# A change to a kernel

A Trainium2 kernel in raw Bass. Each change is traced through the code before it is run; then its result is given, and at the end why.

## The inputs

From the reference program:

~~~python
D_MODEL = 1024
BATCH = 1
SEQ = 512
DEPTH = 2
GRID_W = 64
Q_BLOCK = 128
ROPE_THETA = 10000.0
EPS = 1e-6
GQA_HEADS = 8
GQA_KV_HEADS = 2
GQA_GROUP = GQA_HEADS // GQA_KV_HEADS
GQA_HEAD_DIM = 64
GQA_WIDTH = GQA_HEADS * GQA_HEAD_DIM
GQA_KV_WIDTH = GQA_KV_HEADS * GQA_HEAD_DIM
MLA_HEADS = 8
MLA_Q_RANK = 256
MLA_KV_RANK = 128
MLA_NOPE_DIM = 64
MLA_ROPE_DIM = 32
MLA_V_DIM = 64
MLA_QK_DIM = MLA_NOPE_DIM + MLA_ROPE_DIM
MLA_WIDTH = MLA_HEADS * MLA_V_DIM
MIX_WIDTH = GQA_WIDTH + MLA_WIDTH
IN_SIZES = (GQA_WIDTH, GQA_KV_WIDTH, GQA_KV_WIDTH, MLA_Q_RANK, MLA_KV_RANK + MLA_ROPE_DIM)
IN_WIDTH = sum(IN_SIZES)
IN_OFFSETS = tuple(int(v) for v in np.cumsum(IN_SIZES)[:-1])
MEM_TOKENS = 256
MEM_HEADS = 4
MEM_HEAD_DIM = 128
MEM_WIDTH = MEM_HEADS * MEM_HEAD_DIM
N_EXPERTS = 16
EXPERT_FF = 512
EC_CAPACITY_FACTOR = 2
CHUNK = 64
D_MIX = D_MODEL
A_WIDTH = D_MIX // 4
A_HEADS = 4
A_HEAD_DIM = A_WIDTH // A_HEADS
A_BLOCK = 128
POOL_WINDOWS = (2, 4, 8, 16)
def setup_inputs(seed=0):
    out = dict(first_inputs(seed))
    for name, value in second_inputs(seed + 1).items():
        if name != "x":
            out[name + "_2"] = value
    return out
def setup_inputs(seed=0):
    import zlib
    import numpy as np
    out = dict(_drawn_inputs(seed))
    spreads = {}
    factors = {'ln_mem': 7.04, 'ln_mem_kv': 4.555, 'a_vnorm_g_2': 4.468, 'conv_b_2': 2.714}
    for name, (base, spread) in spreads.items():
        noise = np.random.default_rng([zlib.crc32(name.encode()), seed]).standard_normal(out[name].shape)
        drawn = base * np.exp(spread * noise) if base else spread * noise
        out[name] = __import__('jax').numpy.asarray(drawn.astype(out[name].dtype))
    for name, factor in factors.items():
        out[name] = (out[name] * factor).astype(out[name].dtype)
    return out
~~~

## The kernel

This version passes the check below. Parts that the changes do not touch are left out, as marked.

~~~python
from contextlib import ExitStack
import concourse.bass as bass
from concourse import mybir
F32 = mybir.dt.float32
F32R = mybir.dt.float32r
ALU = mybir.AluOpType
ACT = mybir.ActivationFunctionType
AX = mybir.AxisListType
EPS = 1e-6
KB = 1024
NT = 4
D = 1024
NSTAGE = 6
NW = 3
LAG = 5
NS = 39
N1 = 13
V1 = dict(ln_mix=(0, 8), ln_mem=(8, 8), ln_mem_kv=(16, 8), ln_ffn=(24, 8), qn=(32, 1), kn=(33, 1),
          mla_q=(34, 2), mla_kv=(36, 1), on=(37, 8))
NV1 = 45
V2 = dict(norm1=(0, 8), a_vnorm=(8, 2), b_scale=(10, 2), c_norm=(12, 4), norm2=(16, 8),
          conv_w=(24, 132), conv_b=(156, 44))
NV2 = 200
# ... lines 24 to 30 stand in the diff
    def __init__(self, sem, step=1):
        self.sem, self.step, self.n, self.val, self.strict = sem, step, 0, {}, False
    def mark(self, *keys):
        self.n += self.step
        for k in keys:
            self.val[k] = self.n
        return self.sem, self.step
    def point(self, *key):
        self.val[key] = self.n
    def at(self, *key):
        assert not self.strict or key in self.val, key
        return self.sem, self.val.get(key, 0)
    def free(self, b, n):
        return self.sem, self.val.get(("free", b, n), 0)
class Queue:
    def __init__(self, eng):
        self.eng, self.seen = eng, {}
    def wait_ge(self, sem, value):
        if self.seen.get(id(sem), 0) < value:
            self.eng.wait_ge(sem, value)
            self.seen[id(sem)] = value
class Dry:
    def same(self, *a, **k):
        return self
    matmul = transpose = activation = tensor_tensor = tensor_scalar = scalar_tensor_tensor = same
    tensor_copy = tensor_reduce = reciprocal = max = match_replace = tensor_tensor_scan = same
# ... lines 57 to 63 stand in the diff
OSQ = {4: 0, 0: 1, 1: 2, 2: 3, 3: 2, 5: 3, 6: 2, 7: 3}
OSQ_PAST = {3: 1, 5: 2, 6: 3, 7: 5}
OSQ_ADD = {1: 0, 2: 0, 3: 0, 5: 4, 6: 4}
OSQ_SUM = {3: (0, 3), 6: (4, 6), 7: (7, None)}
def place(i):
    if N1 <= i < N1 + 3:
        return NS + i - N1
    return i if i < N1 else (i - 3) % NS
class Order:
    def __init__(self):
# ... lines 74 to 76 left out
        self.cur = self.loaded = self.split = 0
        self.limit = NCH
# ... lines 79 to 82 left out
    def do(self, *step):
        self.steps.append(step)
    def take(self):
        b = min((b for b in self.banks if not b["held"]), key=lambda b: b["since"])
        b["held"] = True
        b["n"] += 1
        return b["i"], b["n"] - 1
    def drop(self, u):
        b = self.banks[u[0]]
        assert b["held"] and b["n"] - 1 == u[1]
        self.turn += 1
        b["held"], b["since"] = False, self.turn
# ... lines 95 to 104 left out
    def load(self, after=None):
        i = self.loaded
        if i >= min(NCH, self.limit):
            return
        self.loaded += 1
        self.do("load", i, after)
    def route_split(self, l):
        i = self.split
        assert i >= NW and i - NW in self.rel
        while self.loaded <= i:
            self.load()
        self.split += 1
        self.do("wroute", l, i)
        self.load()
    def do_split(self):
        i = self.split
        if i in ROUTE:
            return False
        if i >= min(NCH, self.limit) or (i >= NW and i - NW not in self.rel):
            return False
        while self.loaded <= i:
            self.load()
        self.split += 1
        if i in KROPE:
            self.do("wkrope", KROPE.index(i), i)
            self.load()
# ... lines 131 to 136 left out
        self.load()
        return True
    def half_split(self, l, h):
        i = self.split
        self.do("wlo_half", l, i, h)
        if h:
            self.split += 1
            self.load()
# ... lines 145 to 148 left out
    def chunk(self, ahead=2):
        i = self.cur
        self.cur += 1
# ... lines 152 to 156 left out
    def fm(self, src, ns, N=512):
        i = self.chunk()
        u = self.take()
        self.do("fm", i, u, src, N)
# ... lines 161 to 164 left out
    def tm(self, src, K, ntile, out, before={}):
        us = [self.take() for _ in range(ntile)]
        for c in range(K // 2):
            if c in before:
                before[c]()
            i = self.chunk()
            for m in range(ntile):
                if (c, m) in before:
                    before[c, m]()
                last = c == K // 2 - 1
                self.do("tm", i, us[m], src, c, m, last, m == ntile - 1)
                if last:
                    out(m, us[m], i)
            self.rel.add(i)
# ... lines 179 to 183 left out
    def om(self, src, K, h, out, before={}):
# ... lines 185 to 197 left out
    def residual(self, ns):
        def go(f, u, key):
            self.do("add", (ns,), f, u, key)
# ... lines 201 to 211 left out
    def scale(self, ns, between=lambda: None):
        if ns == 6:
            self.do("nstat6", self.u6)
            self.drop(self.u6)
        elif ns:
            u = self.take()
            self.do("nstat", ns, u)
            self.drop(u)
        between()
        for part in ((0, 1) if ns == 6 else (0,)):
            u = self.take()
            self.do("nturn", ns, u, part)
            self.drop(u)
    def head(self, ns, s, scaled=True):
# ... lines 226 to 238 left out
        self.scale(ns, third)
# ... lines 240 to 306 left out
    def att_sums(self, l, p):
# ... lines 308 to 312 left out
        def sums():
# ... lines 314 to 316 left out
            self.do("osum", l, p, u)
# ... lines 318 to 335 left out
    def mixer(self, l):
# ... lines 337 to 339 left out
        ns = 3 * l
# ... lines 341 to 440 left out
        self.attention("mix", l, 8, 2, 512, between)
        self.do("point", "attended", l)
        self.do("mem_load", l)
        def rows():
            self.tick()
            self.do("mem_rows", l)
        self.om(("y", l), 8, 0, self.residual(3 * l + 1), {(0, 1): self.tick, 1: self.tick, (1, 2): rows, 3: self.flush})
        self.om(("y", l), 8, 1, self.residual(3 * l + 1),
                {c: lambda c=c: self.feat(("memkv", l), 2, 4 * c - 4) for c in (1, 2)})
# ... lines 450 to 473 stand in the diff
            self.do("mem_q", l, j, u, i)
            self.drop(u)
        def scores(d):
            u = self.take()
            self.do("mscores", l, d, u)
            self.drop(u)
        def turn_p(d):
            u = self.take()
            self.do("mturn", l, d, u)
# ... lines 483 to 494 left out
        scores(1)
        share(0)
        share(1)
        query(2)
        turn_p(0)
        scores(2)
        turn_p(1)
        scores(3)
        share(2)
# ... lines 504 to 510 stand in the diff
        turn_p(3)
        scores(5)
        values(0)
        share(4)
        share(5)
        values(1)
        scores(6)
        turn_p(4)
        scores(7)
        self.do("point", "scored", l)
        for i in range(26, 29):
            self.do("eload", l, i, ("scored",))
# ... lines 523 to 528 left out
        def last():
            values(3)
            self.do("point", "mem_done", l)
            for i in range(29, 34):
                self.do("eload", l, i, ("mem_done",))
        self.om(("mo", l), 4, 0, self.residual(3 * l + 2), {(0, 1): lambda: turn_p(6), (0, 2): both, (0, 3): last})
        self.om(("mo", l), 4, 1, self.residual(3 * l + 2), {(1, 0): lambda: self.route_split(l)})
        assert self.split == self.limit
        for j in range(NSTAGE):
            self.do("eload", l, 3 + j, ("split", self.limit - NSTAGE + j))
        self.do("point", "mem_out", l)
        for j in range(34, 38):
            self.do("eload", l, j, ("mem_out",))
    def moe(self, l):
        self.do("point", "moe", l)
        n = 192
        self.eload, self.ecur = NS + 3, 0
        def used(i):
            if place(i) >= NS:
                return
            if self.eload < n:
                self.do("eload", l, self.eload, ("chunk", i))
                self.eload += 1
            elif 3 <= place(i) < 3 + NSTAGE:
                self.limit = NCH
                self.load(("echunk", l, i))
# ... lines 555 to 557 left out
        assert self.split == self.cur == self.limit
        self.do("point", "router", l)
        u2 = self.take()
        self.do("nstat", 3 * l + 2, u2)
        self.drop(u2)
        for j in range(16, 22):
            self.do("eload", l, j, ("router",))
# ... lines 565 to 575 left out
                self.drop(u)
                if half:
                    self.do("xstore", l, m)
            del parts[:k]
        xtok(1)
        self.do("exp", l)
        xtok(3)
        u = self.take()
        self.do("softmax1", l, u)
        xtok(len(parts))
# ... lines 586 to 591 stand in the diff
        self.drop(u2)
        u2 = self.take()
        self.do("count", l, u2)
        self.drop(u2)
        def choose(j):
            self.do("select", l, j)
            u = self.take()
            self.do("gate", l, j, u)
            self.drop(u)
            if j < 2:
# ... lines 602 to 663 left out
        self.do("eload", l, 41, ("fetched",))
# ... lines 665 to 691 left out
    def mixer2(self, l):
        s = ("mix2", l)
        self.do("point", "mixer2", l)
        ns = 6 + 2 * l
# ... lines 696 to 740 left out
        def intra(p, keys, then):
            for j in keys:
# ... lines 743 to 778 left out
        def vout(m, u, i):
# ... lines 780 to 786 left out
        self.tm(s, 8, NT, vout, {c: lambda c=c: between(c) for c in range(4)})
# ... lines 788 to 815 left out
    def ffn(self, l):
        s = ("ffn", l)
        ns = 7 + 2 * l
# ... lines 819 to 867 left out
        self.tm(("inner", l), 22, NT, close(0), {2 * m + 2: lambda m=m: turn(m) for m in range(NT)})
        self.tm(("inner", l), 22, NT, close(1))
        self.do("final", NT - 1)
    def whole(self):
        self.do("start")
        for _ in range(NSTAGE):
            self.load()
# ... lines 875 to 908 left out
        assert self.cur == NCH
# ... lines 910 to 914 left out
class Layout:
    def __init__(self, nc, ps, dram):
        self.ps, self.dram = ps, dram
        n = [0]
        def at(name, off, shape, dt=F32):
            n[0] += 1
            return nc.alloc_sbuf_tensor_at(f"{name}_{n[0]}", shape, dt, offset=B0 + off)
        def A(name, off, shape, dt=F32):
            return at(name, OA + off, shape, dt)
# ... lines 924 to 966 left out
        self.stage = [at(f"stage{i}", OST + 4 * KB * i, [128, 1024]) for i in range(NSTAGE)]
# ... lines 968 to 1001 left out
        self.kT = A("kT", 24 * KB, [128, 4, 256])
# ... lines 1003 to 1011 left out
        self.eT = [self.eT] * 6 + [at("hT6", OH + 8 * KB, [128, 4, 128]), self.eT]
        self.Yh = at("Yh", OH + 12 * KB, [128, 1024], F32R)
        self.row = at("row", OH + 28 * KB, [128, 8, 64])
        self.SelT = at("SelT", OH + 30 * KB, [128, 512], F32R)
        self.Sel = T("Sel", 4 * KB, [128, 4, 256], F32R)
        self.Yl = T("Yl", 4 * KB, [128, 1024], F32R)
        self.th = T("th", 8 * KB, [128, 512])
        early = [A(f"ws{i}", (64 + 4 * i) * KB, [128, 1024]) for i in range(6)]
        wa = [A(f"wa{i}", 4 * i * KB, [128, 1024]) for i in range(16)]
        wr = [at(f"wr{i}", OWH + 4 * KB * i, [128, 1024]) for i in range(6)]
# ... lines 1022 to 1029 stand in the diff
        self.upto = T("upto", 4 * KB, [128, 128])
        self.ones = T("ones", 4 * KB + 512, [128, 128])
        self.mask = T("mask", 5 * KB, [128, 4, 16])
        self.aff = T("aff", 10 * KB, [128, 4, 16])
        self.posT = T("posT", 10 * KB + 256, [128, 4, 16])
        self.lg = T("lg", 10 * KB + 512, [128, 4, 16])
        self.affr = T("affr", 10 * KB + 768, [128, 4, 8, 8], F32R)
        self.m8 = T("m8", 11 * KB + 768, [16, 8])
        self.lgT = T("lgT", 6 * KB, [128, 512])
        self.Ar = [[A(f"Ar{i}_{j}", 5 * KB * i + 2 * (0, 1024, 1792, 2304)[j], [128, 512 - 128 * j]) for j in range(4)]
# ... lines 1040 to 1064 left out
        for l in range(2):
# ... lines 1066 to 1069 left out
            self.acts["memkv", l] = acts_of(self.mTh, self.mTl, 8)
            self.acts["y", l] = acts_of(self.ygh, self.ygl, 4) + acts_of(self.y1h, self.y1l, 4)
            self.acts["inner", l] = acts_of(self.inh, self.inl, 22)
    def pair(self, kind, l, p, h):
        if kind == "mem":
            return [(self.qT[:, p, :], self.kT[:, p, :])], lambda kt: self.mV[:, kt, 128 * p:128 * p + 128]
# ... lines 1076 to 1080 left out
    def expert(self, l, i):
        wg, wu, wd = self.dram["wg"], self.dram["wu"], self.dram["wd"]
# ... lines 1083 to 1102 left out
VEC0 = {"mix": "ln_mix", "memkv": "ln_mem_kv", "mem": "ln_mem", "moe": "ln_ffn"}
# ... lines 1104 to 1106 left out
def gain(M, s, l, k):
    if (s, l) == ("mix2", 0):
        return M.lng1[:, k:k + 1]
    if s in VEC0:
        c = l * NV1 + V1[VEC0[s]][0] + k
    else:
        c = 2 * NV1 + l * NV2 + V2[{"mix2": "norm1", "ffn": "norm2"}[s]][0] + k
    return M.vecs[:, c:c + 1]
def vec1(M, l, n, k=0):
    c = l * NV1 + V1[n][0] + k
    return M.vecs[:, c:c + 1]
def vec2(M, l, n, k=0):
# ... lines 1119 to 1125 left out
def pe_program(eng, S, M, steps):
    q, pe = Queue(eng), eng
    def claim(u):
        b, n = u
        if n:
            q.wait_ge(*S.act.free(b, n - 1))
            q.wait_ge(*S.dve.free(b, n - 1))
        return M.ps[b]
# ... lines 1134 to 1145 left out
    for name, *a in steps:
# ... lines 1147 to 1193 left out
        elif name == "nstat":
# ... lines 1195 to 1204 left out
            t.then_inc(*S.pe.mark(("nstat", ns)))
        elif name == "nturn":
# ... lines 1207 to 1216 left out
            t.then_inc(*S.pe.mark(("nturn", ns, part)))
        elif name == "fm":
            i, u, src, N = a
            q.wait_ge(*S.whi.at("w", i))
            q.wait_ge(*S.wlo.at("w", i))
            o = claim(u)[:, 0:N]
# ... lines 1223 to 1275 left out
        elif name == "tm":
# ... lines 1277 to 1288 left out
            if last and lastm:
                t.then_inc(*S.pe.mark(("tm", i, m), ("w", i)))
            elif last:
                t.then_inc(*S.pe.mark(("tm", i, m)))
# ... lines 1293 to 1381 left out
            kind, l, n, u = a
            o = claim(u)
            Pr = M.Pr[kind][n % 4]
            q.wait_ge(*S.act.at("exp", kind, l, n))
            for kt in range(NKEY[kind] // 128):
                t = pe.transpose(o[:, kt * 128:(kt + 1) * 128], Pr[:, kt * 128:(kt + 1) * 128], M.ident)
            t.then_inc(*S.pe.mark(("turn_p", kind, l, n)))
        elif name == "mscores":
            l, d, u = a
# ... lines 1391 to 1397 stand in the diff
            t.then_inc(*S.pe.mark(("mscores", l, d)))
        elif name == "mturn":
            l, d, u = a
            o = claim(u)
            q.wait_ge(*S.dve.at("mshare", l, d))
            for kt in range(2):
                for i in range(2):
                    c = kt * 256 + i * 128
                    t = pe.transpose(o[:, c:c + 128], M.Pr["mem"][d % 2][:, i, kt * 128:(kt + 1) * 128], M.ident)
# ... lines 1407 to 1439 left out
        elif name == "osum":
# ... lines 1441 to 1452 left out
            t.then_inc(*S.pe.mark(("osum", l, p)))
# ... lines 1454 to 1456 left out
            q.wait_ge(*S.act.at("lgT", l))
            q.wait_ge(*S.dve.at("gsum"))
            for m in range(NT):
                t = pe.matmul(o[:, m * 16:(m + 1) * 16], M.lgT[:, m * 128:(m + 1) * 128], M.gsum[:, :], start=True, stop=True)
            t.then_inc(*S.pe.mark(("lg_turn", l)))
        elif name == "softmax1":
            l, u = a
            o = claim(u)
            q.wait_ge(*S.dve.at("aff", l))
# ... lines 1466 to 1475 stand in the diff
            for m in range(NT):
                t = pe.transpose(o[:, m * 16:(m + 1) * 16], M.work[:, m * 128:(m + 1) * 128], M.ident[0:16, 0:16])
            t.then_inc(*S.pe.mark(("work_turn", l)))
        elif name == "count":
            l, u = a
            o = claim(u)
            mask = M.mask[:, :, :].rearrange("p m e -> p (m e)")
            q.wait_ge(*S.dve.at("upto", l))
            q.wait_ge(*S.pool.at("ones", l))
# ... lines 1485 to 1531 left out
        elif name == "expert1":
# ... lines 1533 to 1536 left out
            for e in range(2):
                q.wait_ge(*S.slot[place(c + e)].at("e", l, c + e))
                w.append(M.slots[l][place(c + e)])
# ... lines 1540 to 1557 left out
        elif name == "expert2":
            l, j, k, hs, Y, c = a
            w = []
            for e in range(2):
                q.wait_ge(*S.slot[place(c + e)].at("e", l, c + e))
                w.append(M.slots[l][place(c + e)])
# ... lines 1564 to 1642 left out
def act_program(eng, S, M, steps):
    q, ac = Queue(eng), eng
    def copy(o, i, *keys, f=ACT.Copy, **kw):
        return ac.activation(o, i, f, **kw).then_inc(*S.act.mark(*keys))
    for name, *a in steps:
        if name == "point":
            S.act.point("point", *a)
        elif name == "start":
            ac.dma_start(M.c0[:, :], M.dram["c0"]).then_inc(*S.c0.mark(("c0",)))
# ... lines 1652 to 1654 left out
        elif name == "x_sq":
            m, = a
            q.wait_ge(*S.x_in[m].at("x_in"))
            ac.activation(M.xsq[:, m, :], M.xn[:, m, :], ACT.Square, scale=1.0 / 32.0,
# ... lines 1659 to 1664 left out
        elif name == "prep":
# ... lines 1666 to 1668 left out
            if src[0] != "moe":
                q.wait_ge(*S.vec.at("vec"))
                copy(M.acts[src][k][0], M.x[:, k, :], ("hi", src, k), scale=gain(M, *src, k))
            if ns == 0:
                continue
            if k > 1:
                q.wait_ge(*(S.pe if ns == 6 else S.pool).at("nacc", ns, k - 2 if ns == 6 else max(k - 2, 1)))
            copy(M.nsq[k % 2][:, :], M.x[:, k, :], ("nsq", ns, k), f=ACT.Square)
        elif name == "nturn":
            ns, u, part = a
            q.wait_ge(*S.pe.at("nturn", ns, part))
            copy((M.R0 if part else M.R[ns])[:, :], M.ps[u[0]][:, :], ("R", ns, part), ("free",) + u)
        elif name == "whi":
            i, = a
# ... lines 1683 to 1690 stand in the diff
        elif name == "whi_half":
            l, i, h = a
            c = slice(512 * h, 512 * h + 512)
            q.wait_ge(*S.stage[i % NSTAGE].at("load", i))
            q.wait_ge(*S.pe.at("w", i - NW))
            ac.activation(M.whi[i % NW][:, c], M.stage[i % NSTAGE][:, c], ACT.Copy).then_inc(*S.whi.mark(("w", i, h), ("w", i)))
        elif name == "feat":
            (s, l), us, ntile, k0 = a
            N = ntile * 128
            q.wait_ge(*S.pe.at("point", "attended", l))
            q.wait_ge(*S.dve.at("point", "attended", l))
            q.wait_ge(*S.pool.at("point", "attended", l))
# ... lines 1703 to 1708 stand in the diff
            b = M.ps[u[0]]
            ac.activation(b[:, :], M.xt[:, m, h * 512:(h + 1) * 512], ACT.Square, scale=1.0 / 32.0,
                          accum_out=M.st[:, 4 * h + m:4 * h + m + 1]).then_inc(
                *S.act.mark(("ss", 10, m, h), ("free",) + u))
        elif name == "final":
            m, = a
            q.wait_ge(*S.pool.at("scale", 10, m))
            q.wait_ge(*S.dve.at("closed", m))
            q.wait_ge(*S.pe.at("point", "closing", m))
            copy(M.xn[:, m, 0:512], M.xt[:, m, 0:512], ("final", m), scale=M.st[:, 8 + m:9 + m])
# ... lines 1719 to 1742 left out
        elif name == "head_hi":
# ... lines 1744 to 1748 left out
            else:
                copy(M.qs[2 * int(tile[1]) + g][r, :], M.raw[SLOT[tile]][r, :], ("qh", l, tile, g), ("heads", l, tile, g),
                     scale=64 ** -0.5)
# ... lines 1752 to 1759 left out
        elif name == "mq":
            l, h, u, i0, i1 = a
            q.wait_ge(*S.pe.at("mq", l, h))
            copy(M.mq[0:64, h, :], M.ps[u[0]][0:64, :], ("mq", l, h), ("free",) + u, scale=96 ** -0.5)
# ... lines 1764 to 1851 left out
        elif name == "mem_rows":
            l, = a
            for m in range(2):
                q.wait_ge(*S.mem_in[m].at("mem", l))
                ac.activation(M.mj[:, m, :], M.mx[:, m, :], ACT.Square, scale=1.0 / 32.0,
                              accum_out=M.st[:, 12 + m:13 + m]).then_inc(*S.act.mark(("mj", l, m)))
        elif name == "mem_k":
# ... lines 1859 to 1861 left out
            copy(M.kT[:, j, :], M.ps[u[0]][:, 0:256], ("mem_k", l, j), ("free",) + u)
        elif name == "mem_v":
            l, m, u, i = a
            q.wait_ge(*S.pe.at("tm", i, m))
            copy(M.mV[:, m, :], M.ps[u[0]][:, :], ("mem_v", l, m), ("free",) + u)
        elif name == "mem_q":
            l, j, u, i = a
            q.wait_ge(*S.dve.at("rs", i))
            copy(M.qT[:, j, :], M.ps[u[0]][:, :], ("mem_q", l, j), ("free",) + u, scale=128 ** -0.5)
        elif name == "logits":
# ... lines 1872 to 1877 stand in the diff
            copy(M.lg[:, :, :], M.lg[:, :, :], ("exp", l), f=ACT.Exp)
        elif name == "xtok":
            l, m, half, u = a
            q.wait_ge(*S.pe.at("xtok", l, m, half))
            q.wait_ge(*S.pe.at("point", "router", l))
            all_before(q, S, "moe", l)
            o = M.xtk[:, m, half * 512:half * 512 + 512].rearrange("p (c k r) -> p c k r", c=2, k=2)
            x = M.ps[u[0]][:, :].rearrange("p (c r k) -> p c k r", c=2, k=2)
            copy(o, x, ("xtok", l, m, half), ("free",) + u)
        elif name == "xstore":
# ... lines 1888 to 1890 left out
            ac.dma_start(M.dram["xrow"][l][m * 128:(m + 1) * 128, :], M.xtk[:, m, :]).then_inc(*S.xrow[m].mark(("xrow", l)))
        elif name == "xg":
            l, = a
            q.wait_ge(*S.pe.at("nstat", 3 * l + 2))
# ... lines 1895 to 1897 left out
        elif name == "gx":
# ... lines 1899 to 1901 left out
            for k, u in enumerate(us):
                q.wait_ge(*S.pe.at("gx", l, k))
                copy(M.xin[:, k, :], M.ps[u[0]][:, 0:128], ("gx", l, k), ("free",) + u,
                     scale=M.gperm[:, 8 * l + k:8 * l + k + 1])
        elif name == "xT":
# ... lines 1907 to 1911 left out
            for i in range(2 if j == 0 and h == 0 else 0, 4):
                k = 4 * h + i
                copy(M.xin[:, k, :], M.ps[u[0]][:, i * 128:(i + 1) * 128],
                     *((("xin", l, j, h), ("free",) + u) if i == 3 else ()), scale=M.gperm[:, 8 * l + k:8 * l + k + 1])
        elif name == "act":
# ... lines 1917 to 1921 left out
            copy(M.th[:, :], M.ps[G[0]][:, :], ("th", l, j), f=ACT.Tanh, scale=M.st[:, 168 + j:169 + j])
# ... lines 1923 to 1930 left out
        elif name == "yout":
# ... lines 1932 to 1936 left out
            copy(M.Yh[:, h * 512:(h + 1) * 512], M.ps[u[0]][:, :], ("Yh", l, j, h),
                 scale=M.st[:, 160 + j:161 + j])
# ... lines 1939 to 1952 left out
        elif name == "blend":
            l, j, u = a
            q.wait_ge(*S.pe.at("blend", l, j))
            copy(M.xb[j][:, 16:528], M.ps[u[0]][:, :], ("blend", l, j), ("free",) + u, scale=vec2(M, l, "b_scale", j))
        elif name == "V2":
            l, m, u, i = a
            q.wait_ge(*S.pe.at("tm", i, m))
            c = ROWS[6 + 2 * l] + m
            copy(M.V[:, m, :], M.ps[u[0]][:, :], ("V2", l, m), ("free",) + u, scale=M.st[:, c:c + 1])
# ... lines 1962 to 1993 left out
        elif name == "silu_g":
            l, j, u, i = a
            q.wait_ge(*S.dve.at("rs", i))
            copy(M.g[:, j, :], M.ps[u[0]][:, :], ("tanh_g", l, j), f=ACT.Tanh, scale=0.5)
# ... lines 1998 to 2003 left out
        elif name == "conv":
# ... lines 2005 to 2012 left out
            copy(M.t3[s + c][:, :], M.ps[u[0]][:, :], ("conv", l, j, c), f=ACT.Identity, bias=vec2(M, l, "conv_b", t),
                 scale=vec2(M, l, "conv_w", 88 + t))
        elif name == "taps":
            l, j, c, u = a
            if c == 0:
                s = 3 * (j % 2)
                q.wait_ge(*S.dve.at("conv", l, j, 0))
                copy(M.t3[s + 2][:, :], M.t3[s][:, :], ("tanh_f", l, j), f=ACT.Tanh, scale=0.5)
# ... lines 2021 to 2024 left out
def pool_program(eng, S, M, steps):
# ... lines 2026 to 2029 left out
    def power(o, n, *keys):
        after_own()
        gp.tensor_tensor(o, o, M.mhalf[:, 0:n], ALU.pow).then_inc(*S.pool.mark(*keys))
    q.wait_ge(*S.c0.at("c0"))
    q.wait_ge(*S.vec.at("vec"))
    for name, *a in steps:
# ... lines 2036 to 2043 left out
        elif name == "final":
            m, = a
            q.wait_ge(*S.dve.at("ss", 10, m))
            power(M.st[:, 8 + m:9 + m], 1, ("scale", 10, m))
# ... lines 2048 to 2057 left out
        elif name == "nstat0":
            q.wait_ge(*S.dve.at("nstat", 0))
            power(M.st[:, 0:4], 4, ("npow", 0))
        elif name == "nstat":
            ns, u = a
            q.wait_ge(*S.dve.at("nstat", ns))
# ... lines 2064 to 2120 left out
        elif name == "fetch":
# ... lines 2122 to 2128 left out
            gp.indirect_dma_start(M.xr[:, :], None, M.dram["xrow"][l][:, :],
                                  bass.IndirectOffsetOnAxis(M.idx[:, j:j + 1], 0)).then_inc(
                *S.xr.mark(("xr", l, j)))
        elif name == "m2_zero":
            l, = a
            q.wait_ge(*S.pe.at("nturn", 6 + 2 * l, int(l == 0)))
# ... lines 2135 to 2149 left out
def sp_program(eng, S, M, steps):
    q, sp = Queue(eng), eng
    for name, *a in steps:
        if name == "start":
            for m in range(NT):
                sp.dma_start(M.xn[:, m, :], M.dram["x"][m * 128:(m + 1) * 128, :]).then_inc(*S.x_in[m].mark(("x_in",)))
            sp.dma_start(M.vecs[:, :], M.dram["vecs"]).then_inc(*S.vec.mark(("vec",)))
        elif name == "load":
            i, after = a
            if i >= NSTAGE:
                q.wait_ge(*S.whi.at("w", i - NSTAGE))
# ... lines 2161 to 2167 stand in the diff
            sp.dma_start(M.lng[:, :], M.dram["fing"][0, 0:1, :].rearrange("a (k p) -> p (a k)", p=128),
                         allow_slow_non_contiguous=True).then_inc(
                *S.fing.mark(("fing", 0)))
        elif name == "mem_load":
            l, = a
            all_before(q, S, "attended", l)
            for m in range(2):
                sp.dma_start(M.mx[:, m, :], M.dram["mem"][m * 128:(m + 1) * 128, :]).then_inc(
                    *S.mem_in[m].mark(("mem", l)))
            if l == 0:
                for i in range(2):
                    c = i * NV1 + V1["ln_ffn"][0]
                    for half in range(2):
                        for k in range(2):
                            r, col = slice(64 * half, 64 * half + 64), 8 * i + k
                            sp.dma_start(M.gperm[r, col:col + 7:2], M.dram["vecs"][k::2, c + half:c + half + 7:2],
                                         allow_slow_non_contiguous=True).then_inc(*S.gperm.mark(("gperm",)))
        elif name == "mk_rope":
# ... lines 2186 to 2189 left out
            sp.dma_start(M.mk[64:128, 2 * p:2 * p + 2, :],
                         M.krope[64:128, :].unsqueeze(1).to_broadcast([64, 2, 512])).then_inc(*S.mk[p].mark(("mk", l)))
        elif name == "head_swap":
# ... lines 2193 to 2197 left out
            for r, o in QUARTERS:
                sp.dma_start(M.sq[s][r, :], M.raw[s][o, :]).then_inc(*S.swap[i % 2].mark(("head", l, tile)))
        elif name == "key_dup":
# ... lines 2201 to 2204 left out
            for t in (M.kh, M.kl):
                sp.dma_start(f(t[g][o, :]), f(t[g][r, :])).then_inc(*S.dup[g].mark(("dup", l)))
        elif name == "swap2":
            l, n = a
            x = (M.k if n % 2 else M.q)[:, n // 2, :]
            q.wait_ge(*S.act.at("qk", l, n))
            if n > 1:
                q.wait_ge(*S.dve.at("rot2", l, n - 2))
            for r, o in QUARTERS:
                sp.dma_start(M.rt[n % 2][r, :], x[o, :]).then_inc(*S.swap[n % 2].mark(("qk", l, n)))
# ... lines 2215 to 2224 stand in the diff
                q.wait_ge(*S.pe.at("gx", l, 1))
                q.wait_ge(*S.xr.at("xr", l, 0))
            elif after[0] == "stored":
                q.wait_ge(*S.act.at("xg", l, NT - 1))
                for m in range(NT):
                    q.wait_ge(*S.xrow[m].at("xrow", l))
            elif after[0] == "split":
                q.wait_ge(*S.whi.at("w", after[1]))
                q.wait_ge(*S.wlo.at("w", after[1]))
            elif after[0] == "chunk":
                q.wait_ge(*S.pe.at("e", l, after[1]))
            elif after[0] == "router":
                q.wait_ge(*S.pe.at("point", "router", l))
            s = place(i)
            sp.dma_start(M.slots[l][s][:, :], M.expert(l, i)).then_inc(*S.slot[s].mark(("e", l, i)))
        elif name == "rope_load":
            l, = a
            q.wait_ge(*S.pe.at("e", l, 171))
            for i, t in enumerate((M.cosg, M.sing)):
                sp.dma_start(t[:, :], M.dram[("rope1", "rope2")[l]][i]).then_inc(*S.rope.mark(("rope", l + 1)))
        elif name == "m2_load":
            l, = a
            all_before(q, S, "mixer2", l)
            s = M.dram["sgu"]
            sp.dma_start(M.sg[:, :, :], s[l, :, 0:512].rearrange("p (h t) -> p h t", h=4)).then_inc(
                *S.sgu[0].mark(("sgu", l)))
            sp.dma_start(M.bias[:, :, :], s[l, :, 512:768].rearrange("p (h t) -> p h t", h=2)).then_inc(
                *S.sgu[1].mark(("sgu", l)))
            sp.dma_start(M.bw[:, :, :], s[l, :, 768:1024].rearrange("p (h t) -> p h t", h=2)).then_inc(
                *S.sgu[2].mark(("sgu", l)))
            sp.dma_start(M.icnt[:, :, :], M.dram["pool"][:, 0:1024].rearrange("p (h t) -> p h t", h=2)).then_inc(
                *S.pool_in.mark(("pool", l)))
            sp.dma_start(M.dt[:, :, :], M.dram["dtab"]).then_inc(*S.dtab.mark(("dtab", l)))
        elif name == "fg_load":
            q.wait_ge(*S.act.at("hi", ("inner", 1), 21))
            q.wait_ge(*S.dve.at("lo", ("inner", 1), 21))
            sp.dma_start(M.fg[:, :], M.dram["fing"][1]).then_inc(*S.fing.mark(("fing", 1)))
        elif name == "final":
            m, = a
            for h, done in enumerate((S.act, S.dve)):
                c = slice(512 * h, 512 * h + 512)
                q.wait_ge(*done.at("final", m))
                sp.dma_start(M.dram["out"][m * 128:(m + 1) * 128, c], M.xn[:, m, c]).then_inc(*S.out[m].mark(("out",)))
# ... lines 2268 to 2270 left out
def dve_program(eng, S, M, steps):
    q, ve = Queue(eng), eng
    def tt(o, a, b, op, *keys):
        ve.tensor_tensor(o, a, b, op).then_inc(*S.dve.mark(*keys))
    def stt(o, a, s, b, op0, op1, *keys):
        ve.scalar_tensor_tensor(out=o, in0=a, scalar=s, in1=b, op0=op0, op1=op1).then_inc(*S.dve.mark(*keys))
    def ts(o, a, s1, op0, *keys, s2=None, op1=None):
        if op1 is None:
            ve.tensor_scalar(o, a, s1, None, op0).then_inc(*S.dve.mark(*keys))
        else:
            ve.tensor_scalar(o, a, s1, s2, op0, op1).then_inc(*S.dve.mark(*keys))
# ... lines 2282 to 2296 left out
    for name, *a in steps:
        if name == "point":
            S.dve.point("point", *a)
        elif name == "nstat0":
            q.wait_ge(*S.act.at("x_sq", NT - 1))
            ts(M.st[:, 0:4], M.st[:, 0:4], EPS, ALU.add, ("nstat", 0))
# ... lines 2303 to 2307 left out
        elif name == "low":
# ... lines 2309 to 2314 left out
            stt(lo, M.x[:, k, :], gain(M, *src, k), f(hi), ALU.mult, ALU.subtract, ("lo", src, k))
# ... lines 2316 to 2321 left out
        elif name == "nstat":
            ns, u = a
            q.wait_ge(*S.pe.at("nstat", ns))
            ts(M.st[:, 0:4], M.ps[u[0]][:, 0:4], 1.0 / 1024, ALU.mult, ("nstat", ns), ("free",) + u, s2=EPS, op1=ALU.add)
# ... lines 2326 to 2344 left out
            ve.tensor_reduce(M.ksel[:, 0:32], M.ident.rearrange("p (g e) -> p e g", g=4), AX.X, ALU.add).then_inc(*S.dve.mark())
            after_own()
            ve.tensor_copy(M.ksel[:, 32:48], M.ksel[:, 16:32]).then_inc(*S.dve.mark())
            ve.tensor_copy(M.ksel[:, 48:64], M.ksel[:, 0:16]).then_inc(*S.dve.mark(("ksel",)))
            tt(M.lng2[:, :, 1], M.lng[:, :], M.lng[:, :], ALU.mult)
            ve.memset(M.lng2[:, :, 0], 1.0).then_inc(*S.dve.mark(("lng",)))
        elif name == "wlo":
            i, = a
            q.wait_ge(*S.whi.at("w", i))
# ... lines 2354 to 2361 stand in the diff
            l, i = a
            q.wait_ge(*S.stage[i % NSTAGE].at("load", i))
            q.wait_ge(*S.pe.at("w", i - NW))
            c = l * NV1 + V1["ln_ffn" if name == "wroute" else "ln_mix"][0]
            ve.tensor_tensor(M.wrt[i % NW][:, :].rearrange("p (k e) -> p k e", k=8),
                             M.stage[i % NSTAGE][:, :].rearrange("p (k e) -> p k e", k=8)[:, :, 0:32],
                             M.vecs[:, c:c + 8].unsqueeze(2).to_broadcast([128, 8, 32]),
                             ALU.mult).then_inc(*S.wlo.mark(("w", i)))
        elif name == "wlo_half":
            l, i, h = a
            c = slice(512 * h, 512 * h + 512)
            q.wait_ge(*S.whi.at("w", i, h))
            ve.tensor_tensor(M.wlo[i % NW][:, c], M.stage[i % NSTAGE][:, c], f(M.whi[i % NW][:, c]),
                             ALU.subtract).then_inc(*S.wlo.mark(("w", i, h), ("w", i)))
        elif name == "feat":
            (s, l), us, ntile, k0 = a
            N = ntile * 128
            for k, u in enumerate(us, k0):
                hi, lo = M.acts[s, l][k]
                q.wait_ge(*S.act.at("hi", (s, l), k))
                stt(lo[:, 0:N], M.ps[u[0]][:, 0:N], gain(M, s, l, k), f(hi[:, 0:N]), ALU.mult, ALU.subtract,
                    ("lo", (s, l), k), ("free",) + u)
        elif name == "add":
            ns, k, u, key = a
            q.wait_ge(*S.pe.at(*key))
            o = M.x[:, k, :]
            if ns == (7,):
                q.wait_ge(*S.dve.at("lnf", k))
            if ns[0] == "e" and ns[2] == 7:
                keys = [("x", 3 * ns[1] + 3, k)]
            else:
                keys = [("x",) + ns + (k,)]
            tt(o, o, M.ps[u[0]][:, :], ALU.add, ("free",) + u, *keys)
        elif name == "close":
            m, h, u, i = a
            q.wait_ge(*S.pe.at("tm", i, m))
# ... lines 2398 to 2413 left out
        elif name == "oscale":
            l, g, u = a
            q.wait_ge(*S.pe.at("osum", l, 4 * g + 3))
# ... lines 2417 to 2429 left out
        elif name == "lat":
# ... lines 2431 to 2433 left out
            for i, tile in enumerate(tiles):
# ... lines 2435 to 2438 left out
                keys = [("lat", l, t, i)]
                if i == len(tiles) - 1:
                    keys += [("lat", l, t), ("free",) + u]
                stt(M.tmp[i][:, :], M.raw[SLOT[tile]][:, :], vec1(M, l, "mla_q" if t == "cq" else "mla_kv", i),
                    M.ps[u[0]][:, :], ALU.mult, ALU.mult, *keys)
# ... lines 2444 to 2554 left out
        elif name == "y":
# ... lines 2556 to 2574 left out
            keys = [("y", l, g, j)]
            if g == 1 and j == 3:
                keys.append(("free",) + u)
            stt(M.tmp[j % 2][:, :], M.oT[:, POS["mix"][i], :], vec1(M, l, "on", i), rs, ALU.mult, ALU.mult, *keys)
# ... lines 2579 to 2614 left out
        elif name == "topk":
            l, u, u2 = a
            q.wait_ge(*S.pe.at("aff_turn", l))
            q.wait_ge(*S.pe.at("nstat", 3 * l + 2))
# ... lines 2619 to 2632 left out
            ts(M.mask[:, :, :], M.ps[u2[0]][:, 0:64].rearrange("p (m e) -> p m e", m=4), 0.0, ALU.is_lt, ("mask", l),
               ("free",) + u2)
# ... lines 2635 to 2664 left out
            ve.tensor_reduce(h, o[:, 4:6], AX.X, ALU.add).then_inc(*S.dve.mark(("free",) + u))
# ... lines 2666 to 2839 left out
        elif name == "final":
            m, = a
            q.wait_ge(*S.pool.at("scale", 10, m))
# ... lines 2843 to 2845 left out
def build(nc, x_in, mem_in, wpk, wg, wu, wd, vecs_in, c0_in, rope1_in, rope2_in, dtab_in, pool_in, sgu_in,
          fing_in, out):
    with ExitStack() as ctx:
        sems = []
        def signal(name, step=1):
            s = Signal(ctx.enter_context(nc.semaphore(name)), step)
            sems.append(s)
            return s
        S = Semaphores(signal)
# ... lines 2855 to 2860 stand in the diff
        for program in programs:
            program(Dry(), S, M, steps)
        for s in sems:
            s.n, s.strict = 0, True
        block = ctx.enter_context(nc.Block())
        @block.tensor
        def _(e):
            pe_program(e, S, M, steps)
        @block.scalar
# ... lines 2870 to 2880 left out
class Semaphores:
    def __init__(self, signal):
        self.pe, self.act, self.dve, self.pool = (signal(f"{e}_done") for e in ("pe", "act", "dve", "pool"))
        self.whi, self.wlo = signal("w_high"), signal("w_low")
        self.c0, self.vec = signal("const_in", 16), signal("vecs_in", 16)
        self.x_in = [signal(f"x_in{m}", 16) for m in range(NT)]
        self.out = [signal(f"out{m}", 16) for m in range(NT)]
        self.stage = [signal(f"stage_in{i}", 16) for i in range(NSTAGE)]
        self.slot = [signal(f"expert_in{i}", 16) for i in range(NS + 3)]
# ... lines 2890 to 2895 stand in the diff
        self.swap = [signal(f"swap_in{m}", 16) for m in range(2)]
        self.mem_in = [signal(f"mem_in{m}", 16) for m in range(2)]
        self.sgu = [signal(f"sgu_in{m}", 16) for m in range(3)]
        self.pool_in = signal("pool_in", 16)
def _consts(np):
    c0 = np.zeros((128, NC0), np.float32)
    c0[:, C_ID:C_ID + 128] = np.eye(128)
    R = np.zeros((128, 128), np.float32)
    for b in (0, 64):
# ... lines 2905 to 2943 left out
def kernel(**inputs):
# ... lines 2945 to 2948 left out
    I = {k: np.asarray(v) for k, v in inputs.items()}
# ... lines 2950 to 2984 left out
    wpk = np.stack(ch)
# ... lines 2986 to 3013 left out
    order = dict(x=I["x"][0], mem=I["mem"][0], wpk=wpk, wg=I["w_gate"], wu=I["w_up"], wd=I["w_down"],
# ... lines 3015 to 3017 left out
    for name, a in order.items():
        a = np.ascontiguousarray(a)
        arrays[f"in_{name}"] = a
        args.append(nc.dram_tensor(f"in_{name}", a.shape, _mybir.dt.from_np(a.dtype), kind="ExternalInput").ap())
    args.append(nc.dram_tensor("out_0", (512, 1024), F32, kind="ExternalOutput").ap())
# ... lines 3023 to 3025 left out
~~~

## The check

Each version is built for the chip and then run in the instruction-level simulator with its race detector on. The run must end, and the outputs must be finite and agree with the reference within bounds. A version can fail by a data race, a semaphore race, a deadlock, NaN or inf, wrong values, a read of memory that it has not written, or a refusal by the build. The simulator fills memory that was never written with NaN and refuses most reads of bytes that still belong to an earlier tile.

## Change 1, to the kernel above

~~~diff
--- before.py
+++ after.py
@@ -24,7 +24,11 @@
 NV = 2 * (NV1 + NV2)
 C_ID, C_RT, C_B64, C_ONE, C_IOTA, C_MH = 0, 128, 256, 258, 259, 323
 NC0 = 339
-NCH = 268
+NK1 = 3
+AHEAD = tuple(range(59, 59 + NK1))
+NCH = 268 - NK1
+ROWS_OF = [i for i in range(268) if i not in AHEAD]
+FIRST2 = 76 - NK1
 B0 = 16512
 OX, OH, OA, OST, OWH, OWL, OT, OC = (k * KB for k in (0, 16, 48, 136, 160, 172, 184, 196))
 class Signal:
@@ -57,7 +61,7 @@
     memset = dma_start = indirect_dma_start = wait_ge = then_inc = same
 SEQ = dict(mix=(4, 0, 1, 2, 3, 5, 6, 7), mem=(0, 1, 2, 3))
 POS = {kind: {p: i for i, p in enumerate(seq)} for kind, seq in SEQ.items()}
-ROUTE = (37, 75)
+ROUTE = (37, FIRST2 - 1)
 KROPE = (3, 41)
 DVE_TURN = (1, 3)
 EARLY = {0: ("k", 0), 1: ("k", 0), 2: ("q0", 0), 3: ("q0", 0), 4: ("q0", 1), 5: ("q0", 1), 6: ("k", 1), 7: ("k", 1)}
@@ -450,24 +454,35 @@
     def memory(self, l):
         self.do("point", "memory", l)
         self.do("early", l)
-        self.limit = self.cur + 17
+        self.limit = self.cur + (17 - NK1 if l else 17)
         ns = 3 * l + 1
         def key(j):
             i, u = self.fm(("memkv", l), None, 256)
             self.do("mem_k", l, j, u, i)
             self.drop(u)
-        key(0)
-        key(1)
+        def nstat():
+            u = self.take()
+            self.do("nstat", ns, u)
+            self.drop(u)
+        def nturn():
+            u = self.take()
+            self.do("nturn", ns, u, 0)
+            self.drop(u)
         def keys():
             key(2)
             key(3)
-        self.scale(ns, keys)
+        if l:
+            key(3)
+        else:
+            key(0)
+            key(1)
+            self.scale(ns, keys)
         def vout(m, u, i):
             self.do("mem_v", l, m, u, i)
             self.drop(u)
-        self.tm(("memkv", l), 8, 2, vout)
+        self.tm(("memkv", l), 8, 2, vout, {1: nstat, 3: nturn} if l else {})
         self.do("point", "mem_kv", l)
-        for i in range(22, 26):
+        for i in range(22, 26) if l else (22, 23, 10, 11):
             self.do("eload", l, i, ("mem_kv",))
         def query(j):
             i, u = self.fm(("mem", l), ns)
@@ -504,7 +519,7 @@
         share(3)
         query(3)
         self.do("point", "queried", l)
-        for i in (13, 38, 39, 40):
+        for i in (13, 38, 39, 40) if l else (13, 1, 2, 9):
             self.do("eload", l, i, ("queried",))
         turn_p(2)
         scores(4)
@@ -586,6 +601,13 @@
         self.do("xg", l)
         for j in range(14, 16):
             self.do("eload", l, j, ("stored",))
+        if l == 0:
+            for j in range(NK1):
+                u2 = self.take()
+                self.do("key_ahead", j, u2)
+                self.drop(u2)
+            for i in (24, 25, 38, 39, 40):
+                self.do("eload", l, i, ("key_ahead",))
         u2 = self.take()
         self.do("topk", l, u, u2)
         self.drop(u)
@@ -1022,8 +1044,13 @@
         wt = [at(f"wt{i}", OH + (16 + 4 * i) * KB, [128, 1024]) for i in range(3)] + [T("wt3", 0, [128, 1024])]
         wh = [at(f"wh{i}", OH + o * KB, [128, 1024]) for i, o in enumerate((28, 12, 4))]
         ws = at("ws6", OC + 1408, [128, 1024])
-        self.slots = [early[0:3] + [self.stage[(38 * (l + 1) + i) % NSTAGE] for i in range(NSTAGE)] + early[3:] + [ws] +
+        self.slots = [early[0:3] + [self.stage[((38, FIRST2)[l] + i) % NSTAGE] for i in range(NSTAGE)] + early[3:] + [ws] +
                       wr + wa[12:] + wa[4:12] + wa[0:4] + wt + wh for l in range(2)]
+        s = self.slots[0]
+        for i, j in ((1, 35), (2, 36), (9, 37), (10, 21), (11, 22)):
+            s[i], s[j] = s[j], s[i]
+        self.kw = [s[i] for i in (35, 36, 37)]
+        self.mT1 = A("mT1", 80 * KB, [128, 8, 256])
         xg = [T("xg0", 0, [128, 2, 256]), T("xg1", 8 * KB, [128, 2, 256])]
         self.xg = [xg[m // 2][:, m % 2, :] for m in range(NT)]
         self.work = T("work", 2 * KB, [16, 512])
@@ -1391,7 +1418,10 @@
             p, qd = divmod(d, 2)
             o = claim(u)
             q.wait_ge(*S.act.at("mem_q", l, p))
-            q.wait_ge(*S.act.at("mem_k", l, p))
+            if l and p < NK1:
+                q.wait_ge(*S.key_in.at("keys"))
+            else:
+                q.wait_ge(*S.act.at("mem_k", l, p))
             for i in range(2):
                 c = qd * 256 + i * 128
                 t = pe.matmul(o[:, i * 256:(i + 1) * 256], M.qT[:, p, c:c + 128], M.kT[:, p, :], start=True, stop=True)
@@ -1466,10 +1496,18 @@
             for m in range(NT):
                 t = pe.transpose(o[0:16, m * 128:(m + 1) * 128], M.aff[:, m, :], M.ident)
             t.then_inc(*S.pe.mark(("aff_turn", l)))
+        elif name == "key_ahead":
+            j, u = a
+            o = claim(u)[:, 0:256]
+            q.wait_ge(*S.key_w[j].at("key_w"))
+            for k in range(8):
+                q.wait_ge(*S.act.at("feat_ahead", k))
+                t = pe.matmul(o, M.kw[j][:, k * 128:(k + 1) * 128], M.mT1[:, k, :], start=k == 0, stop=k == 7)
+            t.then_inc(*S.pe.mark(("key_ahead", j)))
         elif name == "topk":
             l, u, u2 = a
             o = claim(u2)
-            for r in range(7):
+            for r in range(7 if l else 0):
                 q.wait_ge(*S.dve.at("round", l, r))
                 warm(o, 5)
             q.wait_ge(*S.dve.at("topk", l))
@@ -1683,8 +1721,8 @@
             q.wait_ge(*S.stage[i % NSTAGE].at("load", i))
             if i >= NW:
                 q.wait_ge(*S.pe.at("w", i - NW))
-            if i in (38, 76):
-                q.wait_ge(*S.pe.at("e", i // 38 - 1, 177))
+            if i in (38, FIRST2):
+                q.wait_ge(*S.pe.at("e", int(i > 38), 177))
             ac.activation(M.whi[i % NW][:, :], M.stage[i % NSTAGE][:, :], ACT.Copy).then_inc(*S.whi.mark(("w", i)))
         elif name in ("wroute", "wkrope"):
             S.whi.point("w", a[1])
@@ -1703,6 +1741,10 @@
             for k, u in enumerate(us, k0):
                 q.wait_ge(*S.pe.at("feat", s, l, k))
                 copy(M.acts[s, l][k][0][:, 0:N], M.ps[u[0]][:, 0:N], ("hi", (s, l), k), scale=gain(M, s, l, k))
+                if l == 0:
+                    q.wait_ge(*S.pe.at("osum", l, 7))
+                    q.wait_ge(*S.dve.at("y", l, 0, 3))
+                    copy(M.mT1[:, k, :], M.ps[u[0]][:, 0:N], ("feat_ahead", k), ("free",) + u, scale=gain(M, s, 1, k))
         elif name == "close":
             m, h, u, i = a
             q.wait_ge(*S.dve.at("close", m, h))
@@ -1872,6 +1914,10 @@
             l, u, i = a
             q.wait_ge(*S.pe.at("fm", i))
             copy(M.lgT[:, :], M.ps[u[0]][:, :], ("lgT", l), ("free",) + u)
+        elif name == "key_ahead":
+            j, u = a
+            q.wait_ge(*S.pe.at("key_ahead", j))
+            copy(M.kw[j][:, 0:256], M.ps[u[0]][:, 0:256], ("key_ahead", j), ("free",) + u)
         elif name == "exp":
             l, = a
             q.wait_ge(*S.dve.at("lg", l))
@@ -2161,7 +2207,7 @@
                 q.wait_ge(*S.wlo.at("w", i - NSTAGE))
             if after:
                 q.wait_ge(*S.pe.at("e", *after[1:]))
-            sp.dma_start(M.stage[i % NSTAGE][:, :], M.dram["wpk"][i]).then_inc(*S.stage[i % NSTAGE].mark(("load", i)))
+            sp.dma_start(M.stage[i % NSTAGE][:, :], M.dram["wpk"][ROWS_OF[i]]).then_inc(*S.stage[i % NSTAGE].mark(("load", i)))
         elif name == "start2":
             for i, t in enumerate((M.cosg, M.sing, M.mcs)):
                 sp.dma_start(t[:, :], M.dram["rope1"][i]).then_inc(*S.rope.mark(("rope", 0)))
@@ -2215,10 +2261,24 @@
         elif name == "early":
             l, = a
             all_before(q, S, "memory", l)
-            for i in (0, 1, 2, 9, 10, 11, 12):
+            for j in range(NK1):
+                if l:
+                    sp.dma_start(M.kT[:, j, :], M.dram["kmem"][:, 256 * j:256 * j + 256]).then_inc(
+                        *S.key_in.mark(("keys",)))
+                else:
+                    sp.dma_start(M.kw[j][:, :], M.dram["wpk"][AHEAD[j]]).then_inc(*S.key_w[j].mark(("key_w",)))
+            for i in (0, 1, 2, 9, 10, 11, 12) if l else (0, 12):
                 sp.dma_start(M.slots[l][i][:, :], M.expert(l, i)).then_inc(*S.slot[i].mark(("e", l, i)))
+        elif name == "key_ahead":
+            j, u = a
+            q.wait_ge(*S.act.at("key_ahead", j))
+            sp.dma_start(M.dram["kmem"][:, 256 * j:256 * j + 256], M.kw[j][:, 0:256]).then_inc(*S.key_out.mark(("key_out",)))
         elif name == "eload":
             l, i, after = a
+            if after[0] == "key_ahead":
+                q.wait_ge(*S.pe.at("key_ahead", NK1 - 1))
+                if i > 37:
+                    q.wait_ge(*S.key_out.at("key_out"))
             if after[0] in ("mem_kv", "queried", "scored", "mem_done", "mem_out"):
                 q.wait_ge(*S.pe.at("point", after[0], l))
             elif after[0] == "fetched":
@@ -2354,8 +2414,8 @@
             q.wait_ge(*S.stage[i % NSTAGE].at("load", i))
             if i >= NW:
                 q.wait_ge(*S.pe.at("w", i - NW))
-            if i in (38, 76):
-                q.wait_ge(*S.pe.at("e", i // 38 - 1, 177))
+            if i in (38, FIRST2):
+                q.wait_ge(*S.pe.at("e", int(i > 38), 177))
             ve.tensor_tensor(M.wlo[i % NW][:, :], M.stage[i % NSTAGE][:, :], f(M.whi[i % NW][:, :]),
                              ALU.subtract).then_inc(*S.wlo.mark(("w", i)))
         elif name in ("wroute", "wkrope"):
@@ -2855,6 +2915,7 @@
         ps = [ctx.enter_context(nc.psum_tensor(f"ps{i}", [128, 512], F32)) for i in range(8)]
         M = Layout(nc, ps, dict(x=x_in, mem=mem_in, wpk=wpk, wg=wg, wu=wu, wd=wd, vecs=vecs_in, c0=c0_in, rope1=rope1_in,
                                 rope2=rope2_in, dtab=dtab_in, pool=pool_in, sgu=sgu_in, fing=fing_in, out=out,
+                                kmem=nc.dram_tensor("kmem", (128, 256 * NK1), F32, kind="Internal").ap(),
                                 xrow=[nc.dram_tensor(f"xrow{l}", (512, D), F32, kind="Internal").ap() for l in range(2)]))
         steps = Order().whole()
         programs = (pe_program, act_program, dve_program, pool_program, sp_program)
@@ -2890,6 +2951,8 @@
         self.xrow = [signal(f"rows_out{m}", 16) for m in range(NT)]
         self.xr = signal("rows_in", 16)
         self.gperm = signal("gains_in", 16)
+        self.key_w = [signal(f"key_weights{j}", 16) for j in range(NK1)]
+        self.key_out, self.key_in = signal("keys_out", 16), signal("keys_in", 16)
         self.rope, self.fing, self.dtab = signal("rope_in", 16), signal("fing_in", 16), signal("dtab_in", 16)
         self.mk = [signal(f"key_rope{p}", 16) for p in range(4)]
         self.dup = [signal(f"key_dup{g}", 16) for g in range(2)]
~~~

### Trace

1. The hunks in order.
 - Constants: three wpk rows (59..61) leave the stream, `NCH` = 265, `FIRST2` = 73.
 - `ROUTE` = (37, 72).
 - `memory`: layer 1 computes only key 3, with `nstat`/`nturn` inside the value `tm`; two eload lists change for l=0.
 - `queried` list for l=0.
 - `moe` l=0: three `key_ahead` steps and five eloads.
 - Layout: stage order by `FIRST2`, five slot swaps for l=0, `kw`, and `mT1` at A+80 KB.
 - PE: `mscores` waits `key_in`; new `key_ahead`; no warm rounds in `topk` for l=0.
 - ACT: `whi` condition, a second copy in `feat`, and `key_ahead`.
 - SP: `ROWS_OF`, `early`, `key_ahead`, eload waits.
 - DVE: `wlo` condition.
 - `kmem` in DRAM; semaphores `key_w[3]`, `key_out`, `key_in`.

2. Chunk counting. Memory of layer 0 covers 17 chunks ending at route 37, so it begins at 21 with keys 21..24. Layer 1 begins at 38, so its keys were 59..62, and `AHEAD` = (59, 60, 61) is keys 0..2. Then cur = 59, limit = 59+14 = 73, route = 72 = `FIRST2 - 1`. `ROWS_OF[58]` = 58, `ROWS_OF[59]` = 62 (key 3), `ROWS_OF[264]` = 267. The shift of 3 leaves `i % NW` unchanged. Stage slots: `stage[(73+j)%6]` equals `stage[(67+j)%6]`, and the eload waits on the split of `limit - 6 + j` = 67+j. They agree.

3. Slot swaps, l=0. The list has 0..2 early0-2, 3..8 stages, 9..11 early3-5, 12 ws, 13..18 wr, 19..22 wa12-15, 23..30 wa4-11, 31..34 wa0-3, 35..38 wt0-3, 39..41 wh. After the swaps slots 1, 2, 9 are wt0-2; 10, 11 are wa14, wa15; 35..37 are early1-3 (A+68..80 KB); 21, 22 are early4-5 (A+80..88 KB). `mT1` is 8*256*4 = 8 KB, ending at 88 KB, exactly the end of the A region (OST - OA = 88 KB).

4. Which chunk fills which buffer? `(22, 23, 10, 11)` go to places 19, 20, 10, 11, that is wa12..15, the former buffers. `(13, 1, 2, 9)` go to wh0, wt0..2, also as before. After `key_ahead`, 24 and 25 go to 21 and 22 (over `mT1`) and 38..40 to 35..37 (over `kw`). `early` now loads only 0 and 12. Every first-round chunk is loaded once.

5. Overwriting `mT1` and `kw`. Chunks 24 and 25 wait for PE `key_ahead` 2, after all reads of `mT1`. Chunks 38..40 also wait `key_out` at 48, after three stores. ACT writes `kw[j][:, 0:256]` only after PE has signalled `("key_ahead", j)`. Closed.

6. Do the keys reach layer 1? SP has waited for `key_out` = 48 before chunk 38 of layer 0, and the same queue later issues the `kT` loads, so the stores have landed. The Trainium skill's DMA page says only the completion semaphore orders such pairs; that wait supplies it. The three loads raise `key_in` to 48, one mark key holds the last value, and `mscores` waits for 48. Key 3 is still written by ACT under `mem_k`. `all_before(... "memory", l)` precedes the write of `kT`. No gap shows.

7. PE `key_ahead` operands: F32 weights `[128,128]` per k, moving `mT1[:, k, :]` with 256 columns, output 1 KB of one bank, start at k=0 and stop at k=7. `claim` waits for the previous user. `key_w[j]` is one DMA, 16. Legal. Deadlock: PE needs `feat_ahead` (issued long before) and `key_w` (SP in `early`); SP's later waits are on PE and its own stores. No cycle in the printed lines.

8. Layer 1 `tm` with `{1: nstat, 3: nturn}`: K = 8 gives c = 0..3, so both hooks run before the queries need R. The removed `scale` wrapped the same two steps. Closed.

9. Placement of the `mT1` write in `feat`. It runs in the second `om`, from c = 1 and 2, with k = 0..7. It waits for `osum` 7 and `y` (0, 3); the flush precedes it in the first `om`. What A+80..88 KB holds then lies in omitted layout lines, so this cannot be decided here.

10. Now the PSUM side of `feat`. ACT, for each k:
 `copy(M.acts[s, l][k][0]..., M.ps[u[0]][:, 0:N], ("hi", (s, l), k), ...)`, then, for l=0,
 `copy(M.mT1[:, k, :], M.ps[u[0]][:, 0:N], ("feat_ahead", k), ("free",) + u, ...)`.
DVE, for the same k: `q.wait_ge(*S.act.at("hi", (s, l), k))`, then `stt(lo..., M.ps[u[0]][:, 0:N], ...)` with `("free",) + u`.
Is DVE held until `feat_ahead`? Its only printed wait is on `hi`. Is ACT's second copy held until DVE's `lo`? Its waits are `osum` 7 and `y` (0, 3), both earlier events.

11. By hand for k = 0: the hi copy completes and raises `act_done`; DVE starts reading the bank, all 128 partitions, columns 0..255. ACT, its next two waits normally already met, starts reading the same bank and columns. The intervals fall together. For k = 3 and k = 7 the pattern is the same in another bank. In the old code the ACT read ended before the DVE read through the `hi` wait, so the two engines took turns.

12. Does a pair of reads count? The Trainium skill's PSUM page states that any two engines on one bank and quadrant at once raise a collision, ScalarE read with VectorE read included, with wrong data for readers. The check lists a PSUM bank conflict among data races. The `free` marks on both engines protect only the next user of the bank, via `claim`; they say nothing about this pair.

13. Remaining places. `mask` and `topk` for l=0 only drop warm matmuls and their `round` waits; PE still waits for `("topk", l)`. `int(i > 38)` gives 0 for 38 and 1 for 73, matching the old 38 and 76. `rope_load` waits for chunk 171, place 12, which was not swapped.

14. Weighing. Numbering, slot exchange and the DRAM round trip hold together. The unordered pair in `feat` at layer 0 recurs for eight k values, and timing puts both reads right after `hi`. What remains open is whether the detector counts two reads of one bank; the chip's rule says it is a conflict. The forecast is a PSUM bank conflict between ACT's copy to `mT1` and DVE's `lo`.

Verdict before the run: it fails with a data race (chance of passing: 42 in 100).

### Result

The version failed with a data race.

~~~text
PsumBankConflict: PSUM bank conflict (core 0): DVE READ(ps6) and the earlier Activation READ(ps6) both use PSUM bank 6, partitions 0-31, and nothing orders them: the earlier instruction is Activation instruction #214 and engine DVE is only synchronized with Activation instructions through #213.
Prior Instruction I-12262 : ACT Activation out=[dt.float32@mT1_154_202_set:[[2048, 128], [1, 256]]] in=[dt.float32@ps6_set:[[512, 128], [1, 256]], 0, dt.float32@vecs_10_58_set+61:[[490, 128], [1, 1]], 0] func=ActivationFunctionType.Copy  update:S[act_done]++1
Current Instruction I-15256 : DVE TensorScalarPtr wait:S[act_done]>=191 out=[dt.float32r@mTl_95_143_set:[[2048, 128], [1, 256]]] in=[dt.float32@ps6_set:[[512, 128], [1, 256]], dt.float32@vecs_10_58_set+16:[[490, 128], [1, 1]], dt.float32@mTh_94_142_set:[[2048, 128], [1, 256]]] op0=AluOpType.mult reverse0=False op1=AluOpType.subtract reverse1=False apply_transpose=False is_tensor_scalar_addr=False is_scalar_tensor_tensor=True is_tensor_tensor_scan=False negate_second_output=False  update:S[dve_done]++1
~~~

## Trying a fix

Steps 10 to 12 found this: instruction #214 is the `mT1` copy for k = 0 reading ps6, while DVE's `mTl` read waits only for act_done 191, covering ACT through #213. The `mT1` copy must be ordered after `("lo", (s, l), k)`, for every k.

~~~diff
--- before.py
+++ after.py
@@ -1745,4 +1745,5 @@
                     q.wait_ge(*S.pe.at("osum", l, 7))
                     q.wait_ge(*S.dve.at("y", l, 0, 3))
+                    q.wait_ge(*S.dve.at("lo", (s, l), k))
                     copy(M.mT1[:, k, :], M.ps[u[0]][:, 0:N], ("feat_ahead", k), ("free",) + u, scale=gain(M, s, 1, k))
         elif name == "close":
~~~

The bank is now read in turn by ACT for `hi`, DVE for `lo` and ACT for `mT1`. DVE's `lo` needs only `hi` of the same k, which ACT issues first, so no cycle appears in the printed lines. Both `free` marks still guard the next `claim`. The main risk is a fault hidden so far: earlier users of the bytes under `mT1` at A+80 KB stand in left-out lines. Success is more likely than not. Chance of passing: 72 in 100.

The patched version passed the check.

The run confirms that waiting for DVE's `lo` before the `mT1` copy ends the conflict; the patched version was not run on a chip. What the try calls "DVE's `mTl` read" is, in the message, a read of ps6 that writes `mTl`. The patch cures the fault and keeps the whole change. It gives up overlap at layer 0: ACT's copy, and the next `hi` behind it, now wait for DVE's `lo` of the same k. The run reported nothing on the left-out users of A+80 KB, the risk that the forecast named.

## Why change 1 failed

The deciding rule is the Trainium skill's PSUM page: two engines in one bank and quadrant conflict, ScalarE read against VectorE read included. By that page a chip that overlaps them raises `PSUM_COLLISION` and mostly returns wrong data to the readers. Before the change, DVE's wait on `hi` was enough, because the `hi` copy was ACT's only read of the bank.

The trace in hindsight. Steps 10 to 12 decided it. The message settles the doubt step 14 left open, "whether the detector counts two reads of one bank": it does. Step 9 left what lies in A+80..88 KB undecided on omitted layout lines; the patched version keeps `mT1` there with the same two waits and one more, on DVE's `lo`, and the check accepts it. Step 7 says that "SP's later waits are on PE and its own stores", which is wrong: SP's `key_ahead` step also waits for ACT's `("key_ahead", j)`. ACT's step waits in turn only for PE's, so this closes no cycle in the printed lines. Step 12 is wrong in one sentence: the check as printed names a data race but does not list a PSUM bank conflict under it; only the result shows that it is counted there. Step 13 names `mask` beside `topk`, but the diff drops the warm matmuls only in PE's `topk`. None of these slips bears on the cause.

To carry over. When a change adds an access to a PSUM bank, check that it is ordered, one way or the other, with every access that another engine makes to the same bank and quadrant. A wait that covers an earlier access of the same engine does not cover the new one, and two reads conflict too.
